# A change to a kernel

A Trainium2 kernel in raw Bass. Each change is traced through the code before it is run; then its result is given, and at the end why.

## The inputs

From the reference program:

~~~python
D_MODEL = 1024
BATCH = 1
SEQ = 256
DEPTH = 1
POOL_WIDTH = D_MODEL // 2
POOL_WINDOWS = (2, 4, 8, 16)
N_POOL_GROUPS = len(POOL_WINDOWS)
POOL_GROUP = POOL_WIDTH // N_POOL_GROUPS
N_HEADS = 8
HEAD_DIM = 64
ATTN_WIDTH = N_HEADS * HEAD_DIM
MOBA_BLOCK = 256
MOBA_TOPK = 3
Q_CHUNK = 32
D_FF = 4 * D_MODEL
N_BRANCHES = 2
IN_WIDTH = POOL_WIDTH + 3 * ATTN_WIDTH + N_BRANCHES * D_MODEL
EPS = 1e-6
NEG = -1e30
DEPTH_2 = 2
MIX_WIDTH = D_MODEL
CONV_WIDTH = MIX_WIDTH // 2
ATT_WIDTH = MIX_WIDTH - CONV_WIDTH
N_ATT_HEADS = ATT_WIDTH // HEAD_DIM
N_CONV_GROUPS = CONV_WIDTH // HEAD_DIM
CONV_K = 3
N_MEM = 256
N_XHEADS = 4
XHEAD_DIM = D_MODEL // N_XHEADS
D_FF_2 = 2816
Q_BLOCK = 128
IN_COLS = 3 * CONV_WIDTH + 3 * ATT_WIDTH + N_ATT_HEADS
SPLITS = [CONV_WIDTH, 2 * CONV_WIDTH, 3 * CONV_WIDTH,
          3 * CONV_WIDTH + ATT_WIDTH, 3 * CONV_WIDTH + 2 * ATT_WIDTH,
          3 * CONV_WIDTH + 3 * ATT_WIDTH]
_drawn_inputs = setup_inputs
def setup_inputs(seed=0):
    out = dict(first_inputs(seed))
    for name, value in second_inputs(seed + 1).items():
        if name != "x":
            out[name + "_2"] = value
    return out
def setup_inputs(seed=0):
    import zlib
    import numpy as np
    out = dict(_drawn_inputs(seed))
    spreads = {}
    factors = {'b_gate': 8.0,
     'pool_scale': 2.986,
     'norm_mix_post': 2.843,
     'norm_mlp_pre': 3.272,
     'norm_mlp_post': 3.352,
     'g_xattn_2': 7.108,
     'g_mem_2': 4.807}
    for name, (base, spread) in spreads.items():
        noise = np.random.default_rng([zlib.crc32(name.encode()), seed]).standard_normal(out[name].shape)
        drawn = base * np.exp(spread * noise) if base else spread * noise
        out[name] = __import__('jax').numpy.asarray(drawn.astype(out[name].dtype))
    for name, factor in factors.items():
        out[name] = (out[name] * factor).astype(out[name].dtype)
    return out
~~~

## The kernel

This version passes the check below. Parts that the changes do not touch are left out, as marked.

~~~python
from contextlib import ExitStack
import numpy as np
import concourse.bass as bass
from concourse import mybir
F32 = mybir.dt.float32
F32R = mybir.dt.float32r
ALU = mybir.AluOpType
ACT = mybir.ActivationFunctionType
AX = mybir.AxisListType
P = 128
D = 1024
S = 256
TOK = S // P
KT = D // P
BT = KT // 2
HEADS, DH = 8, 64
# ... lines 17 to 29 left out
TRI = 3 * P
# ... lines 31 to 37 left out
LAYER = 2 * FFN + MID
TOTAL = B1_UNITS + LAYERS * LAYER
AHEAD = TOTAL + 2
assert LAYER % RING == 0 and MID % RING == 0 and FFN % RING == 0
C_MIXPRE, C_MLPPRE, C_PSCALE, C_B1 = 0, 8, 16, 20
# ... lines 43 to 62 stand in the diff
    def __init__(self, sem, names):
        self.sem, self.names, self.at = sem, names, 0
        assert len(set(names)) == len(names), names
    def upto(self, name, layer=0):
        return layer * len(self.names) + self.names.index(name) + 1
# ... lines 68 to 75 left out
def program(nc, x, mem, stream, cols, consts, sel, poolmat, poolw, gate_bias, post_gain, final_gain, out):
    with ExitStack() as ctx:
        def sb(name, shape, dt=F32):
            return ctx.enter_context(nc.sbuf_tensor(name, shape, dt))
# ... lines 80 to 87 left out
        xT = sb("xT", [P, KT, 2, S], F32R)
        xT_hi, xT_lo = xT[:, :, 0, :], xT[:, :, 1, :]
        raw = sb("raw", [P, RING, UNIT])
        w_hi, w_lo = sb("w_hi", [P, RING, UNIT], F32R), sb("w_lo", [P, RING, UNIT], F32R)
        sT_hi, sT_lo = sb("sT_hi", [P, 8, S], F32R), sb("sT_lo", [P, 8, S], F32R)
        cst = sb("cst", [P, P + TRI + TRI + S])
        ident = cst[:, 0:P]
        negdist = cst[:, P:P + TRI]
        mask = cst[:, P + TRI:P + 2 * TRI]
        upto = cst[:, P + 2 * TRI:P + 2 * TRI + S]
        sel_r = sb("sel_r", [P, HEADS, P], F32R)
        ones = sb("ones", [P, 2])
        consts2 = sb("consts2", [P, 4, 2])
        colsA = sb("colsA", [P, C_B1 + LAYERS * L_COLS])
        colsL = sb("colsL", [P, L_COLS])
        gfin = sb("gfin", [P, D])
        scratch = sb("scratch", [P, D])
        stat = sb("stat", [P, 6, 6])
        soft = sb("soft", [P, 2, 16])
        inv_row = sb("inv_row", [P, S])
        inv_sq, inv_mem = sb("inv_sq", [P, S]), sb("inv_mem", [P, S])
# ... lines 109 to 115 stand in the diff
        k_hi = spread("k_hi", [P, KT, S])
        qk_tok = sb("qk_tok", [P, 2, TOK, 512])
        v_tok = sb("v_tok", [P, TOK, 512])
        qkT = sb("qkT", [P, 2, 4, S])
        Pb = sb("Pb", [P, 4, 512])
        p_hi = spread("p_hi", [P, XH, 512])
        PTb = sb("PTb", [P, 4, 512])
        v_hi = spread("v_hi", [P, TOK, D])
        cu = sb("cu", [P, 2, TOK, 512])
        p_lo = spread("p_lo", [P, XH, 512])
        zb_tok = sb("zb_tok", [P, TOK, 512])
        uT = sb("uT", [P, 4, 2 + S])
        accT = sb("accT", [P, 4, S])
        k_lo = spread("k_lo", [P, KT, S])
        kTx = sb("kTx", [P, KT, S])
        v_lo = spread("v_lo", [P, TOK, D])
        Vx = sb("Vx", [P, TOK, D])
        q_tok, k_tok = qk_tok[:, 0], qk_tok[:, 1]
        qT, kT = qkT[:, 0], qkT[:, 1]
        zcT = cu[:, 0].rearrange("p t n -> p (t n)").rearrange("p (c n) -> p c n", c=4)
        ysum, osum = zcT[:, 0, :], zcT[:, 1, :]
        zbT = zb_tok[:, :, :].rearrange("p t n -> p (t n)").rearrange("p (c n) -> p c n", c=4)
# ... lines 138 to 144 stand in the diff
        gates = [None] * 4
        gates[0] = kTx[:, 0:4, :].rearrange("p k n -> p (k n)").rearrange("p (t n) -> p t n", t=TOK)
        gates[1] = kTx[:, 4:8, :].rearrange("p k n -> p (k n)").rearrange("p (t n) -> p t n", t=TOK)
        gates[2] = Vx[:, 0, :].rearrange("p (t n) -> p t n", t=TOK)
        gates[3] = Vx[:, 1, :].rearrange("p (t n) -> p t n", t=TOK)
        gbias = cu[:, :, :, :].rearrange("p a t n -> p (a t n)")
        p_tok = PTb[:, 0:2, :]
        yT = PTb[:, 2:4, :].rearrange("p a n -> p (a n)").rearrange("p (c n) -> p c n", c=4)
        pmat = zb_tok[:, :, :].rearrange("p t n -> p (t n)")
        pmat2 = uT[:, :, :].rearrange("p c n -> p (c n)")
        pw = Pb[:, 0, :].rearrange("p (g n) -> p g n", g=4)
        alibi = [accT[:, :, :].rearrange("p c n -> p (c n)"), pmat]
        m_tok = Pb[:, :, :].rearrange("p a n -> p (a n)").rearrange("p (t n) -> p t n", t=TOK)
        gpost = qk_tok[:, :, :, :].rearrange("p a t n -> p (a t n)")
        relu = Pb[:, 0:2, :]
        up_whole, up_part = PTb[:, 0:2, :], PTb[:, 2:4, :]
        sq = Pb[:, 2:4, :].rearrange("p a (k n) -> p (a k) n", k=2)
        sel_in = Vx[:, 0, :].rearrange("p (h n) -> p h n", h=HEADS)
        out_tok = Vx
        ps = ctx.enter_context(nc.psum_tensor("ps", [P, 8, 512], F32))
# ... lines 165 to 194 left out
        b_pe, b_act, b_dve = Steps(sem("b_pe"), B1_PE), Steps(sem("b_act"), B1_ACT), Steps(sem("b_dve"), B1_DVE)
        l_pe, l_act, l_dve = Steps(sem("l_pe"), L_PE), Steps(sem("l_act"), L_ACT), Steps(sem("l_dve"), L_DVE)
# ... lines 197 to 227 left out
        def two_banks(b):
            return ps[:, b:b + 2, :].rearrange("p b (k n) -> p (b k) n", k=2)
# ... lines 230 to 281 left out
        def _(pe):
# ... lines 283 to 370 left out
            def flipped(r3, c, part, banks, tiles=None, half_sem=None):
# ... lines 372 to 403 left out
                else:
                    if tiles is not None:
                        pe.wait_ge(turn_lo, tiles + BT)
                    for f in range(4):
                        for k in range(4):
                            last = one(k, f)
                        if f == 1 and half_sem is not None:
# ... lines 411 to 458 left out
            def turn(src, banks, wait=None):
                for k in range(KT):
                    if wait is not None:
# ... lines 462 to 480 left out
            def turn_mem(half):
                if half == 0:
                    pe.wait_ge(mem_in, 32)
                for k in range(4 * half, 4 * half + 4):
                    for t in range(TOK):
                        last = nc.tensor.transpose(ps[:, 2 + (k % 4) // 2, (k % 2) * S + t * P:(k % 2) * S + (t + 1) * P],
                                                   mem_tok[:, t, k * P:(k + 1) * P], ident)
                last.then_inc(mem_T, 1)
            def scores(hp, forget):
                for t, (o0, nk) in enumerate(((0, P), (P, S))):
                    for e in range(2):
                        rows = slice(e * DH, e * DH + DH)
                        last = mm(ps[:, 4 + e, o0:o0 + nk], qT[rows, hp, t * P:(t + 1) * P], kT[rows, hp, 0:nk],
                                  t == 0, not forget and t == 1)
                if forget:
                    for t, (o0, nk) in enumerate(((0, P), (P, S))):
                        for e in range(2):
                            rows = slice(e * DH, e * DH + DH)
                            last = mm(ps[:, 4 + e, o0:o0 + nk], sel_r[rows, 2 * hp + e, :], cT[rows, 0:nk], False, t == 1)
                return last
            def prob_turn(hp):
                for e in range(2):
                    for b in range(3):
                        last = nc.tensor.transpose(ps[:, 4 + e, b * P:(b + 1) * P],
# ... lines 505 to 512 stand in the diff
                        last = mm(ps[e * DH:(e + 1) * DH, 7, q0:S], v_tok[:, t, h * DH:(h + 1) * DH],
                                  PTb[:, 2 * (hp % 2) + e, p0:p1], t == 0, t == 1)
                return last
            A, B, N, U = (0, 1), (2, 3), (4, 5, 6, 7), (0, 1, 2, 3)
            BB = lambda n: b_dve.upto(n)
# ... lines 518 to 520 left out
            for t in range(TOK):
                pe.wait_ge(x_in[t], 16)
                for k in range(KT):
                    last = nc.tensor.transpose(ps[:, N[k // 2], (k % 2) * S + t * P:(k % 2) * S + (t + 1) * P],
                                               res[:, t, k * P:(k + 1) * P], ident)
# ... lines 526 to 532 left out
            pe.wait_ge(b_act.sem, b_act.upto("p"))
            pe.wait_ge(pool_in, 48)
            for g in range(4):
                o = ps[:, 6 + g // 2, (g % 2) * S:(g % 2) * S + S]
                pm = pmat if g < 2 else pmat2
                o0 = (g % 2) * TRI
# ... lines 539 to 545 left out
            pe.wait_ge(b_dve.sem, BB("yT"))
            for g in range(4):
                last = mm(ps[:, 4 + g // 2, (g % 2) * S:(g % 2) * S + S], pw[:, g, :], yT[:, g, :], True, True)
            last.then_inc(b_pe.sem, b_pe.one("pool_mix"))
            flipped(0, 5, 1, A)
            pe.wait_ge(b_dve.sem, BB("qT"))
            wide(0, 6, 0, B)
            wide(0, 7, 1, B)
            for i in range(8):
                hp = i // 2
                if i == 2:
                    pe.wait_ge(b_act.sem, b_act.upto("v"))
                if i == 0:
                    pe.wait_ge(b_dve.sem, BB("kT"))
                if i in (4, 6):
                    pe.wait_ge(b_dve.sem, BB(f"gate{hp - 2}"))
                wide(0, 8 + i, i % 2, (A, B)[hp % 2])
                if i % 2 == 0:
                    if hp:
                        pe.wait_ge(b_dve.sem, BB(f"PT{hp - 1}"))
# ... lines 566 to 572 stand in the diff
                pe.wait_ge(b_dve.sem, BB("PT3"))
                values(3).then_inc(b_pe.sem, b_pe.one("PV3"))
            tall(0, 16, 0, 0, True, False, sT_hi, sT_lo, between=values3, by_half=True)
            tall(0, 17, 2, 0, False, True, sT_hi, sT_lo)
            pe.wait_ge(b_dve.sem, BB("oT_lo3"))
            tall(0, 18, 4, 4, True, False, sT_hi, sT_lo)
            tall(0, 19, 6, 4, False, True, sT_hi, sT_lo)
            for q in range(4):
                pe.wait_ge(b_dve.sem, BB(f"mh{q}"))
# ... lines 582 to 587 left out
            def up(r3, c, jr, j, tiles=None):
                if tiles is not None:
# ... lines 590 to 618 left out
            for l in range(LAYERS):
# ... lines 620 to 651 left out
                def wait_act(n):
                    pe.wait_ge(l_act.sem, l_act.upto(n, l))
                def wait_dve(n):
                    pe.wait_ge(l_dve.sem, l_dve.upto(n, l))
# ... lines 656 to 671 left out
                wait_dve("qT")
                wide(L3, m0 + 5, 0, A)
                wide(L3, m0 + 6, 1, A)
                wait_dve("kT")
                flipped(L3, m0 + 7, 0, B)
                flipped(L3, m0 + 8, 1, B)
                wait_dve("cT")
# ... lines 679 to 685 stand in the diff
                values(0).then_inc(l_pe.sem, l_pe.one("PV0"))
# ... lines 687 to 693 stand in the diff
                values(1).then_inc(l_pe.sem, l_pe.one("PV1"))
                scores(2, True).then_inc(l_pe.sem, l_pe.one("S2"))
# ... lines 696 to 709 stand in the diff
                values(3).then_inc(l_pe.sem, l_pe.one("PV3"))
                wait_dve("KT0")
                wide(L3, m0 + 17, 0, A)
                wide(L3, m0 + 18, 1, A)
                wait_dve("KT1")
                wide(L3, m0 + 19, 0, B)
                wide(L3, m0 + 20, 1, B)
                wait_dve("V0")
                for i, row in enumerate((ysum, osum)):
# ... lines 719 to 721 left out
                last.then_inc(l_pe.sem, l_pe.one("ssq"))
                wait_dve("ycT_lo")
                wait_dve("oT_lo3")
                tall(L3, m0 + 21, 0, 4, True, False, sT_hi, sT_lo)
                tall(L3, m0 + 22, 2, 4, False, True, sT_hi, sT_lo)
                wait_dve("ssq")
                wait_act("V1")
                tall(L3, m0 + 23, 4, 0, True, False, sT_hi, sT_lo)
                tall(L3, m0 + 24, 6, 0, False, True, sT_hi, sT_lo)
# ... lines 731 to 737 left out
                wait_dve("v_lo")
                def x_scores(h):
                    if h == 0:
                        wait_dve("xq_lo0")
# ... lines 742 to 793 left out
        def _(act):
            copy, square, exp = ACT.Copy, ACT.Square, ACT.Exp
            def round_unit(r3, c, width=UNIT):
# ... lines 797 to 799 left out
                nc.scalar.activation(w_hi[:, slot(c), 0:width], raw[:, slot(c), 0:width], copy).then_inc(unit_hi, 1)
# ... lines 801 to 814 left out
            def squares(src, tile, before):
                for t in range(TOK):
# ... lines 817 to 822 left out
                    nc.scalar.activation(out_, ap, square, accum_out=stat[:, tile, t:t + 1]).then_inc(sums, 1)
            def product_squares(i, last_unit, before):
                for q in range(4):
# ... lines 826 to 830 left out
                    nc.scalar.activation(scratch[:, 0:512], ps[:, 4 + q, :], square, scale=D ** -0.5,
                                         accum_out=part[:, q:q + 1]).then_inc(sums, 1)
            def keep_mem(half):
                act.wait_ge(mem_T, half + 1)
                for a in range(2):
                    last = nc.scalar.activation(mem_tok[:, a, half * 512:half * 512 + 512], ps[:, 2 + a, :], copy)
                last.then_inc(mem_ready, 1)
            def probs(hp):
                for e in range(2):
                    h = 2 * hp + e
                    for t, (o0, nk) in enumerate(((0, P), (P, S))):
                        pr = Pb[:, 2 * (hp % 2) + e, o0:o0 + nk]
# ... lines 843 to 852 stand in the diff
            def used(r3, c):
                act.wait_ge(unit_used, upto_unit(r3, c))
            def projected(banks, dst, tile):
                for t in range(TOK):
                    last = nc.scalar.activation(dst(t), ps[:, banks[t], :], copy, scale=rs(tile, t))
# ... lines 858 to 860 left out
            def wait_pe1(n):
                act.wait_ge(b_pe.sem, b_pe.upto(n))
            def wait_dve1(n):
                act.wait_ge(b_dve.sem, b_dve.upto(n))
            def did1(ins, n):
                ins.then_inc(b_act.sem, b_act.one(n))
            act.wait_ge(set_ready, 1)
            nc.scalar.activation(scratch[:, 0:2], ones[:], copy).then_inc(table_ready, 1)
# ... lines 869 to 871 left out
            for k in range(4):
                if k == 2:
                    act.wait_ge(unit_landed[0], 16)
                nc.scalar.activation(w_hi[:, 0, k * 512:(k + 1) * 512], raw[:, 0, k * 512:(k + 1) * 512],
                                     copy).then_inc(first_hi if k < 3 else unit_hi, 1)
# ... lines 877 to 891 left out
            nc.scalar.activation(sel_r[0:DH], sel_in[0:DH], copy).then_inc(sel_ready, 1)
            nc.scalar.activation(sel_r[DH:P], sel_in[0:DH], copy).then_inc(sel_ready, 1)
            wait_pe1("pool_mix")
            for g in range(4):
                last = nc.scalar.activation(sT_hi[:, g, :], ps[:, 4 + g // 2, (g % 2) * S:(g % 2) * S + S], copy,
                                            scale=colsA[:, C_PSCALE + g:C_PSCALE + g + 1])
            did1(last, "ypT_hi")
# ... lines 899 to 901 left out
            used(0, 7)
            did1(projected(B, lambda t: v_tok[:, t, :], T_FFN), "v")
            round_unit(0, 10)
            for hp in range(PAIRS):
# ... lines 906 to 924 stand in the diff
            act.dma_start(gpost, post_gain).then_inc(gpost_in, 16)
            round_unit(0, 20)
            round_unit(0, 21)
            wait_dve1("m1")
# ... lines 929 to 940 left out
            def sq_round(jr, j, tile):
                act.wait_ge(sq_ready, jr + j + 1)
                nc.scalar.activation(sT_hi[:, tile:tile + 4, :], sq, copy).then_inc(sq_hi, 1)
            def half_cross(r3, c, jr, j, half, b=0):
# ... lines 945 to 950 left out
                nc.scalar.activation(tiles2(up_part[:, half, :]), cross_of(b + 2 * half), copy).then_inc(half_crossed, 1)
# ... lines 952 to 981 left out
            for l in range(LAYERS):
                L3 = l * (LAYER // 3)
                def wait_pe(n):
                    act.wait_ge(l_pe.sem, l_pe.upto(n, l))
                def wait_dve(n):
                    act.wait_ge(l_dve.sem, l_dve.upto(n, l))
                def did(ins, n):
                    ins.then_inc(l_act.sem, l_act.one(n))
                def ffn(which, base):
# ... lines 991 to 1001 left out
                    def hid_round(jr, j, k0=0):
                        act.wait_ge(hid_ready, fb + jr + (f0 + j + 1))
                        nc.scalar.activation(sT_hi[:, k0:k0 + 2, :], hid, copy).then_inc(hid_hi, 1)
                    def gate_crossing(jr, j, b=0):
# ... lines 1006 to 1008 left out
                        nc.scalar.activation(gate_cross, cross_of(b), copy).then_inc(gate_crossed, 1)
                    def up_crossing(r3, c, jr, j, b=0):
# ... lines 1011 to 1013 left out
                        nc.scalar.activation(up_cross, cross_of(b + 2), copy).then_inc(up_crossed, 1)
# ... lines 1015 to 1052 left out
                def unit(i):
                    round_unit(L3, m0 + i)
# ... lines 1055 to 1060 left out
                nc.scalar.activation(forget_cols(w_hi, m0 + 4)[:, :, 0:HEADS], forget_raw(m0 + 4), copy).then_inc(unit_hi, 1)
# ... lines 1062 to 1064 left out
                wait_dve("fabs")
                did(nc.scalar.activation(f_exp[0:HEADS], f_abs[0:HEADS], exp, scale=-1.0), "fexp")
                act.wait_ge(l_act.sem, l_act.upto("fexp", l))
                did(nc.scalar.activation(f_ln[0:HEADS], f_exp[0:HEADS], ACT.Ln, bias=1.0), "fln")
# ... lines 1069 to 1071 left out
                unit(9)
                wait_dve("cum")
                nc.scalar.activation(cT[DH:DH + HEADS, :], f_cum[0:HEADS], copy)
                did(nc.scalar.activation(cT[0:HEADS, :], f_cum[0:HEADS], copy), "cT_hi")
                unit(10)
# ... lines 1077 to 1114 stand in the diff
                    last = nc.scalar.activation(sT_hi[:, c, :], accT[:, c, :], copy, scale=colsL[:, L_CONV + c:L_CONV + c + 1])
# ... lines 1116 to 1124 stand in the diff
                did(nc.scalar.activation(k_hi[:], kTx[:], copy), "k_hi")
                unit(22)
                used(L3, m0 + 20)
                did(projected(B, lambda t: Vx[:, t, 512:1024], T_MEM), "V1")
                unit(23)
                wait_pe("ssq")
                act.wait_ge(l_act.sem, l_act.upto("V1", l))
                did(nc.scalar.activation(v_hi[:], Vx[:], copy), "v_hi")
                for i in range(24, 27):
                    unit(i)
                turn_round(turns_before(l, 3), N, colsL[:, L_XAT:L_XAT + KT])
                unit(27)
                wait_dve("osum")
# ... lines 1138 to 1140 left out
                did(nc.scalar.activation(sT_hi[:, 0:4, :], two_banks(0), copy, scale=XDH ** -0.5), "xq_hi0")
# ... lines 1142 to 1144 left out
                did(nc.scalar.activation(sT_hi[:, 4:6, :], tiles_of(2), copy, scale=XDH ** -0.5), "xq_hi1")
                used(L3, m0 + 28)
                did(nc.scalar.activation(sT_hi[:, 6:8, :], tiles_of(3), copy, scale=XDH ** -0.5), "xq_hi2")
# ... lines 1148 to 1177 left out
            for t, done in enumerate((fin_first, fin_act)):
# ... lines 1179 to 1181 left out
                nc.scalar.activation(o, o, copy, scale=rs(T_MIX, t)).then_inc(done, 1)
# ... lines 1183 to 1185 left out
        def _(dve):
            sub, mul, add, mx = ALU.subtract, ALU.mult, ALU.add, ALU.max
# ... lines 1188 to 1192 left out
            def rest(dst, src, hi, gain=None):
                if gain is None:
                    return nc.vector.tensor_tensor(dst, src, hi.bitcast(F32), sub)
                return stt(out=dst, in0=src, scalar=gain, in1=hi.bitcast(F32), op0=mul, op1=sub)
            def turn_rest(before, banks, gain, bs=range(BT)):
                for b in bs:
# ... lines 1199 to 1202 left out
                    else:
                        for k in (2 * b, 2 * b + 1):
                            last = rest(xT_lo[:, k, :], src[:, k % 2, :], xT_hi[:, k, :], gain[:, k:k + 1])
# ... lines 1206 to 1208 left out
            def projected(banks, dst, tile):
                for t in range(TOK):
                    last = nc.vector.tensor_scalar(dst(t), ps[:, banks[t], :], rs(tile, t), None, mul)
                return last
            def maxima(hp, bias):
                for e in range(2):
                    h = 2 * hp + e
                    for t, (o0, nk) in enumerate(((0, P), (P, S))):
                        last = nc.vector.tensor_tensor_reduce(
                            out=Pb[:, 2 * (hp % 2) + e, o0:o0 + nk], in0=ps[:, 4 + e, o0:o0 + nk],
                            in1=bias(e)[:, o0:o0 + nk], scale=-1.0, scalar=BIG, op0=add, op1=ALU.min,
                            accum_out=soft[:, 0, 8 * t + h:8 * t + h + 1])
                return last
            def pair(ap, hp):
# ... lines 1223 to 1238 stand in the diff
            def wait_act1(n):
                dve.wait_ge(b_act.sem, b_act.upto(n))
            def wait_own1(n):
                dve.wait_ge(b_dve.sem, b_dve.upto(n))
            def did1(ins, n):
                ins.then_inc(b_dve.sem, b_dve.one(n))
# ... lines 1245 to 1248 left out
            def over(row, n):
                return row[:, :].unsqueeze(1).to_broadcast([P, n, S])
# ... lines 1251 to 1268 left out
            did1(nc.vector.tensor_copy(yT, two_banks(6)), "yT")
            used(0, 3)
            did1(stt(out=qT, in0=two_banks(2), scalar=DH ** -0.5, in1=over(inv_row, 4), op0=mul, op1=mul), "qT")
            rest_unit(0, 6)
            wait_act1("ypT_hi")
            for g in range(4):
                last = rest(sT_lo[:, g, :], two_banks(4)[:, g, :], sT_hi[:, g, :], colsA[:, C_PSCALE + g:C_PSCALE + g + 1])
            did1(last, "ypT_lo")
            rest_unit(0, 7)
            used(0, 5)
            did1(nc.vector.tensor_tensor(kT, two_banks(0), over(inv_row, 4), mul), "kT")
            rest_unit(0, 8)
            rest_unit(0, 9)
            rest_unit(0, 10)
# ... lines 1283 to 1293 stand in the diff
                    dve.wait_ge(sums, 4)
                for t in range(TOK):
# ... lines 1296 to 1313 stand in the diff
            wait_act1("sig3")
            used(0, 17)
            for half in range(2):
                for t in range(TOK):
                    last = nc.vector.tensor_tensor(m_tok[:, t, half * 512:half * 512 + 512], gates[half][:, t, :],
                                                   ps[:, 2 * half + t, :], mul)
            did1(last, "m1")
            rest_unit(0, 20)
            wait_own1("m1")
            for q in range(4):
# ... lines 1324 to 1328 left out
                did1(nc.vector.tensor_tensor(PTb[:, q, :], gates[2 + half][:, t, :], ps[:, 4 + q, :], mul), f"m2q{q}")
                wait_own1(f"m2q{q}")
                mq = m_tok[:, t, half * 512:half * 512 + 512]
                did1(nc.vector.tensor_tensor(mq, mq, PTb[:, q, :], add), f"mh{q}")
# ... lines 1333 to 1335 left out
            def post_norm(n, gain, name, before):
# ... lines 1337 to 1340 left out
                def onto(q):
                    half, t = divmod(q, TOK)
                    r = res[:, t, half * 512:half * 512 + 512]
                    stt(out=r, in0=Pb[:, q, :], scalar=rs(T_MIX, t), in1=r, op0=mul, op1=add).then_inc(res_ready, 1)
# ... lines 1345 to 1367 left out
            def squared(jr, j):
                if j or not isinstance(jr, int):
                    dve.wait_ge(sq_lo, jr + j)
                for half in range(2):
                    dve.wait_ge(half_summed, 2 * (jr + j) + half + 1)
                    stt(out=tiles2(relu[:, half, :]), in0=tiles2(up_whole[:, half, :]), scalar=0.0, in1=inv_both, op0=mx,
                        op1=mul).then_inc(relu_ready, 1)
                dve.wait_ge(relu_ready, 2 * (jr + j + 1))
                r = relu.rearrange("p a (k n) -> p (a k) n", k=2)
                nc.vector.tensor_tensor(sq, r, r, mul).then_inc(sq_ready, 1)
            def sq_rest(jr, j, tile):
                dve.wait_ge(sq_hi, jr + j + 1)
                rest(sT_lo[:, tile:tile + 4, :], sq, sT_hi[:, tile:tile + 4, :]).then_inc(sq_lo, 1)
# ... lines 1381 to 1412 left out
            def gained(q):
# ... lines 1414 to 1417 left out
                nc.vector.tensor_tensor(out_tok[:, t, cs], res[:, t, cs], gfin[:, cs], mul).then_inc(fin_gain, 1)
            for l in range(LAYERS):
                L3 = l * (LAYER // 3)
                def wait_pe(n):
                    dve.wait_ge(l_pe.sem, l_pe.upto(n, l))
                def wait_act(n):
                    dve.wait_ge(l_act.sem, l_act.upto(n, l))
                def wait_own(n):
                    dve.wait_ge(l_dve.sem, l_dve.upto(n, l))
                def did(ins, n):
                    ins.then_inc(l_dve.sem, l_dve.one(n))
                def onto_res(i, last_unit, base, scale):
                    for q in range(4):
# ... lines 1431 to 1436 left out
                        stt(out=r, in0=ps[:, base + q, :], scalar=scale(t), in1=r, op0=mul, op1=add).then_inc(res_ready, 1)
                        if i == 4 and l == LAYERS - 1 and q < 2:
                            gained(q)
                def ffn(which, base):
# ... lines 1441 to 1445 left out
                    def gate_in(jr, j, inv=None, b=0):
# ... lines 1447 to 1452 left out
                        nc.vector.tensor_tensor(gate_scaled, gate_sum, inv_both, mul).then_inc(gate_by_rms, 1)
                    def hidden(jr, j, b=0):
# ... lines 1455 to 1461 left out
                        stt(out=hid, in0=up_sum, scalar=0.5, in1=gate_act, op0=mul, op1=mul).then_inc(hid_ready, 1)
                    def hid_rest(jr, j, k0=0):
                        dve.wait_ge(hid_hi, fb + jr + (f0 + j + 1))
                        rest(sT_lo[:, k0:k0 + 2, :], hid, sT_hi[:, k0:k0 + 2, :]).then_inc(hid_lo, 1)
# ... lines 1466 to 1492 left out
                def unit(i):
                    rest_unit(L3, m0 + i)
# ... lines 1495 to 1499 left out
                did(nc.vector.tensor_tensor(inv_sq[:], inv_row[:], inv_row[:], mul), "inv_sq")
# ... lines 1501 to 1510 left out
                did(nc.vector.tensor_tensor(kT, two_banks(2), over(inv_row, 4), mul), "kT")
# ... lines 1512 to 1514 left out
                did(nc.vector.tensor_tensor(f_lo[hi], ps[lo, 4, 0:S], inv_row[lo, :], mul), "f_lo")
                did(nc.vector.tensor_tensor(f_hi[hi], ps[hi, 4, 0:S], inv_row[hi, :], mul), "f_hi")
                wait_own("f_hi")
                did(stt(out=f_all[hi], in0=f_hi[hi], scalar=bcol[hi], in1=f_lo[hi], op0=add, op1=add), "f")
                wait_own("f")
                did(stt(out=f_abs[hi], in0=f_all[hi], scalar=-1.0, in1=f_all[hi], op0=mul, op1=mx), "fabs")
                unit(7)
                wait_act("fln")
                did(stt(out=f_neg[hi], in0=f_all[hi], scalar=0.0, in1=f_ln[hi], op0=ALU.min, op1=sub, reverse1=True), "logf")
                wait_own("logf")
                did(nc.vector.tensor_tensor_scan(f_cum[hi], ones[hi, 0:1].to_broadcast([HEADS, S]), f_neg[hi], 0.0, mul, add),
                    "cum")
                unit(8)
                unit(9)
                wait_act("cT_hi")
                nc.vector.tensor_tensor(cT[DH + F_LOW:DH + F_LOW + HEADS, :], f_cum[hi], cT[hi, :].bitcast(F32), sub)
                did(nc.vector.tensor_tensor(cT[lo, :], f_cum[hi], cT[hi, :].bitcast(F32), sub), "cT")
                unit(10)
                def masked(hp):
                    return maxima(hp, lambda e: mask)
# ... lines 1535 to 1545 stand in the diff
                wait_act("zc")
                wait_own("inv_sq")
                did(nc.vector.tensor_tensor(zcT, zcT, over(inv_sq, 4), mul), "zcs")
# ... lines 1549 to 1574 stand in the diff
                        w = colsL[:, L_WCONV + 4 * tap + c:L_WCONV + 4 * tap + c + 1]
                        src = uT[:, c, tap:tap + S]
                        if tap == 0:
                            last = nc.vector.tensor_scalar(accT[:, c, :], src, w, None, mul)
# ... lines 1579 to 1592 stand in the diff
                used(L3, m0 + 14)
# ... lines 1594 to 1616 stand in the diff
                did(nc.vector.tensor_tensor(accT[:, :, :], accT[:, :, :], zbT, mul), "y")
                unit(18)
                wait_act("yc_hi")
                wait_own("y")
# ... lines 1621 to 1628 stand in the diff
                wait_act("oT_hi3")
# ... lines 1630 to 1636 stand in the diff
                did(projected(A, lambda t: Vx[:, t, 0:512], T_MEM), "V0")
                unit(21)
                wait_act("k_hi")
                did(rest(k_lo[:], kTx[:], k_hi[:]), "k_lo")
                unit(22)
                wait_pe("ssq")
                nc.vector.tensor_copy(stat[:, T_CONV, 0:2], ps[:, 0, 0:4:2])
                did(nc.vector.tensor_copy(stat[:, T_ATT, 0:2], ps[:, 0, 4:8:2]), "ssq")
                unit(23)
                wait_act("v_hi")
                did(rest(v_lo[:], Vx[:], v_hi[:]), "v_lo")
# ... lines 1648 to 1650 left out
                for half in range(2):
                    for t in range(TOK):
                        r = res[:, t, half * 512:half * 512 + 512]
                        last = stt(out=r, in0=ps[:, 4 + 2 * half + t, :], scalar=rs(T_CONV, t), in1=r, op0=mul, op1=add)
                did(last, "resconv")
                wait_own("resconv")
# ... lines 1657 to 1659 left out
                for i in range(26, 31):
                    unit(i)
                    if i == 28:
                        wait_act("xq_hi0")
# ... lines 1664 to 1676 left out
                def x_norm(h):
# ... lines 1678 to 1680 left out
                    for t in range(TOK):
                        pr = Pb[:, h, t * S:(t + 1) * S]
# ... lines 1683 to 1707 left out
            stt(out=out_tok[:, 0, 512:D], in0=res[:, 0, 512:D], scalar=rs(T_MIX, 0), in1=gfin[:, 512:D], op0=mul,
                op1=mul).then_inc(fin_first, 1)
            dve.wait_ge(fin_gain, 3)
            dve.wait_ge(post_rstd, post_done(2, 1))
            nc.vector.tensor_scalar(out_tok[:, 1, 512:D], out_tok[:, 1, 512:D], rs(T_MIX, 1), None, mul).then_inc(fin_dve, 1)
        @block.gpsimd
        def _(pool):
            nc.gpsimd.memset(ones[:], 1.0).then_inc(set_ready, 1)
            nc.gpsimd.memset(cT[:].bitcast(F32), 0.0).then_inc(set_ready, 1)
# ... lines 1717 to 1731 left out
            for hp in range(PAIRS):
                if hp == 1:
                    pool.wait_ge(b_pe.sem, b_pe.upto("pool_mean"))
                if hp >= 2:
                    pool.wait_ge(b_dve.sem, b_dve.upto(f"soft{hp - 2}"))
# ... lines 1737 to 1756 left out
            for l in range(LAYERS):
                pool.wait_ge(turn_lo, turns_before(l, 0))
                nc.gpsimd.tensor_copy(colsL[:], colsA[:, bass.ds(l * L_COLS + C_B1, L_COLS)]).then_inc(cols_ready, 1)
                for i, (tile, n_sum, width) in enumerate((
                        (T_FFN, 0, D), (T_MIX, 1, D), (T_ATT, None, 512), (T_CONV, None, 512), (T_XAT, 2, D), (T_FFN, 3, D))):
                    if n_sum is None:
                        pool.wait_ge(l_dve.sem, l_dve.upto("ssq", l))
# ... lines 1764 to 1808 left out
def _constants():
# ... lines 1810 to 1815 left out
    upto = ok.T[0:P, :].astype(np.float32)
# ... lines 1817 to 1858 left out
~~~

## The check

Each version is built for the chip and then run in the instruction-level simulator with its race detector on. The run must end, and the outputs must be finite and agree with the reference within bounds. A version can fail by a data race, a semaphore race, a deadlock, NaN or inf, wrong values, a read of memory that it has not written, or a refusal by the build. The simulator fills memory that was never written with NaN and refuses most reads of bytes that still belong to an earlier tile. The race detector takes semaphore waits and drains, with what follows from them, as order. Queue order serves between TensorE's matmuls and transposes, except in the row-tile case below; on another engine it does not order a compute instruction's write after an earlier compute instruction's read, whatever the distance. It also counts as data races, when nothing orders them, two engines on one PSUM bank and 32-partition quadrant, reads included; two matmuls from different row tiles of one tiling mode into one bank and quadrant; and two Pool instructions in which different Q7 cores both read or both write the same 16 partitions, the cores being counted from each operand's start partition. A wait on an engine's compute instruction covers its earlier compute instructions. Most reads of SBUF or PSUM bytes last written under another tensor's name are refused, padding included.

## Change 1, to the kernel above

~~~diff
--- before.py
+++ after.py
@@ -43,20 +43,20 @@
 L_FFN1, L_MIX, L_MEM, L_XAT, L_FFN2, L_CONV, L_ATT, L_WCONV, L_BF, L_COLS = 0, 8, 16, 24, 32, 40, 44, 48, 60, 68
 B1_PE = ["pool_mean", "pool_mix", "S0", "PT0", "PV0", "S1", "PT1", "PV1", "S2", "PT2",
          "PV2", "S3", "PT3", "PV3"]
-B1_ACT = ["p", "ypT_hi", "v", "exp0", "R0", "exp1", "oT_hi0", "R1", "exp2", "oT_hi1", "R2", "exp3", "oT_hi2",
-          "sig0", "sig1", "sig2", "sig3", "R3", "oT_hi3"]
-B1_DVE = ["yT", "qT", "ypT_lo", "kT", "soft0", "gate0", "rinv0", "rb0", "PT0", "O0", "soft1", "gate1", "rinv1", "rb1", "PT1", "oT_lo0",
-          "O1", "soft2", "gate2", "rinv2", "rb2", "PT2", "oT_lo1", "O2", "soft3", "gate3", "rinv3", "rb3", "PT3", "oT_lo2", "O3", "oT_lo3",
+B1_ACT = ["p", "ypT_hi", "v", "exp0", "oT_hi0", "exp1", "oT_hi1", "exp2", "oT_hi2", "exp3",
+          "sig0", "sig1", "sig2", "sig3", "oT_hi3"]
+B1_DVE = ["yT", "qT", "ypT_lo", "kT", "soft0", "rinv0", "pn0", "gate0", "PT0", "soft1", "rinv1", "pn1", "oT_lo0", "gate1", "PT1",
+          "soft2", "rinv2", "pn2", "oT_lo1", "gate2", "PT2", "soft3", "rinv3", "pn3", "oT_lo2", "gate3", "PT3", "oT_lo3",
           "m1", "m2q0", "mh0", "m2q1", "mh1", "m2q2", "mh2", "m2q3", "mh3", "postmixa", "postmixb", "postmlpa", "postmlpb"]
 L_PE = ["S0", "PT0", "PV0", "S1", "PT1", "PV1", "S2", "PT2", "PV2", "S3", "PT3", "PV3", "ssq",
         "XQ2", "SX0", "SX1", "SX2", "PX0", "SX3", "PX1", "PX2", "PX3"]
-L_ACT = ["fexp", "fln", "v", "cT_hi", "zc", "exp0", "R0", "exp1", "oT_hi0", "R1", "zb", "exp2", "oT_hi1", "R2", "exp3", "oT_hi2",
-         "yc_hi", "ysq", "R3", "oT_hi3", "osq", "k_hi", "V1", "v_hi", "xq_hi0", "xq_hi1", "xq_hi2",
+L_ACT = ["fexp", "fln", "v", "cT_hi", "zc", "exp0", "oT_hi0", "osq0", "exp1", "oT_hi1", "osq1", "exp2", "zb", "oT_hi2", "osq2", "exp3",
+         "yc_hi", "ysq", "oT_hi3", "osq3", "k_hi", "V1", "v_hi", "xq_hi0", "xq_hi1", "xq_hi2",
          "xexp0", "xexp1", "PX0", "xexp2", "PX1", "xexp3", "PX2", "PX3"]
-L_DVE = ["inv_sq", "qT", "bcol", "kT", "f_lo", "f_hi", "f", "fabs", "logf", "cum", "cT", "pad", "soft0", "rinv0", "rb0", "PT0",
-         "zcs", "u", "O0", "soft1", "rinv1", "rb1", "PT1", "oT_lo0", "O1", "soft2", "rinv2", "rb2", "PT2", "oT_lo1", "cv0", "KT0", "O2", "soft3",
-         "zbs", "cv1", "rinv3", "rb3", "PT3", "oT_lo2", "cv2", "y", "ycT_lo", "O3", "KT1", "oT_lo3", "ysum", "osum", "V0", "k_lo", "ssq", "v_lo",
-         "resconv", "xq_lo0", "xq_lo1", "xq_lo2",
+L_DVE = ["inv_sq", "qT", "bcol", "kT", "f_lo", "f_hi", "f", "fabs", "logf", "cum", "cT", "pad", "soft0", "rinv0", "pn0", "PT0",
+         "zcs", "u", "soft1", "rinv1", "pn1", "oT_lo0", "PT1", "soft2", "rinv2", "pn2", "oT_lo1", "PT2", "cv0", "KT0",
+         "soft3", "rinv3", "pn3", "oT_lo2", "zbs", "cv1", "PT3", "cv2", "y", "ycT_lo", "KT1", "oT_lo3", "ysum", "osum", "V0", "k_lo",
+         "ssq", "v_lo", "resconv", "xq_lo0", "xq_lo1", "xq_lo2",
          "xm0", "xneg0", "xm1", "xneg1", "xr0", "xn0", "xm2", "xneg2", "xr1", "xn1", "PX0", "xm3", "xneg3", "xr2", "xn2", "PX1",
          "xr3", "xn3", "PX2", "PX3"]
 class Steps:
@@ -109,7 +109,6 @@
         part = sb("part", [P, 4])
         xmax = sb("xmax", [P, 2, 8])
         rinv = sb("rinv", [P, 16])
-        pair_inv = sb("pair_inv", [P, S])
         bcol = sb("bcol", [P, 1])
         bpick = sb("bpick", [P, HEADS])
         cT = sb("cT", [P, S], F32R)
@@ -138,7 +137,7 @@
         mem_tok = kTx[:, :, :].rearrange("p k n -> p (k n)").rearrange("p (t n) -> p t n", t=TOK)
         f_lo, f_hi, f_all, f_abs, f_exp, f_ln, f_neg, f_cum = (
             PTb[:, i // 2, (i % 2) * S:(i % 2) * S + S] for i in range(8))
-        o_pair, ysq = (a.rearrange("p t n -> p (t n)").rearrange("p (c n) -> p c n", c=4) for a in (q_tok, k_tok))
+        ysq = k_tok.rearrange("p t n -> p (t n)").rearrange("p (c n) -> p c n", c=4)
         osq = scratch[:].rearrange("p (c n) -> p c n", c=4)
         gate_sum, gate_act, up_sum, hid = (tiles2(Pb[:, i, :]) for i in range(4))
         gate_scaled, gate_cross, up_cross = (tiles2(PTb[:, i, :]) for i in range(3))
@@ -505,8 +504,6 @@
                                                    Pb[:, 2 * (hp % 2) + e, b * P:(b + 1) * P], ident)
                 return last
             def values(hp):
-                for t in range(TOK):
-                    nc.tensor.transpose(ps[:, 7, S + t * P:S + (t + 1) * P], pair_inv[:, t * P:(t + 1) * P], ident)
                 for t, (q0, p0, p1) in enumerate(((0, 0, S), (P, S, TRI))):
                     for e in range(2):
                         h = 2 * hp + e
@@ -566,7 +563,7 @@
                         values(hp - 1).then_inc(b_pe.sem, b_pe.one(f"PV{hp - 1}"))
                     scores(hp, False).then_inc(b_pe.sem, b_pe.one(f"S{hp}"))
                 else:
-                    pe.wait_ge(b_act.sem, b_act.upto(f"exp{hp}"))
+                    pe.wait_ge(b_dve.sem, BB(f"pn{hp}"))
                     prob_turn(hp).then_inc(b_pe.sem, b_pe.one(f"PT{hp}"))
             pe.wait_ge(b_dve.sem, BB("gate2"))
             def values3():
@@ -679,7 +676,7 @@
                 scores(0, True).then_inc(l_pe.sem, l_pe.one("S0"))
                 wait_act("v")
                 flipped(L3, m0 + 9, 0, A)
-                wait_act("exp0")
+                wait_dve("pn0")
                 prob_turn(0).then_inc(l_pe.sem, l_pe.one("PT0"))
                 flipped(L3, m0 + 10, 1, A)
                 wait_dve("PT0")
@@ -687,7 +684,7 @@
                 scores(1, True).then_inc(l_pe.sem, l_pe.one("S1"))
                 wait_act("zc")
                 flipped(L3, m0 + 11, 0, B)
-                wait_act("exp1")
+                wait_dve("pn1")
                 prob_turn(1).then_inc(l_pe.sem, l_pe.one("PT1"))
                 flipped(L3, m0 + 12, 1, B)
                 wait_dve("PT1")
@@ -696,14 +693,15 @@
                 tl = turns_before(l, 2)
                 wait_dve("u")
                 flipped(L3, m0 + 13, 0, A, tiles=tl)
-                wait_act("exp2")
+                wait_dve("pn2")
                 prob_turn(2).then_inc(l_pe.sem, l_pe.one("PT2"))
                 flipped(L3, m0 + 14, 1, A, tiles=tl)
                 wait_dve("PT2")
                 values(2).then_inc(l_pe.sem, l_pe.one("PV2"))
                 scores(3, True).then_inc(l_pe.sem, l_pe.one("S3"))
+                wait_act("zb")
                 flipped(L3, m0 + 15, 0, B)
-                wait_act("exp3")
+                wait_dve("pn3")
                 prob_turn(3).then_inc(l_pe.sem, l_pe.one("PT3"))
                 flipped(L3, m0 + 16, 1, B)
                 wait_dve("PT3")
@@ -843,10 +841,8 @@
                         last = nc.scalar.activation(pr, pr, exp, scale=-1.0, bias=soft[:, 0, 8 * t + h:8 * t + h + 1],
                                                     accum_out=soft[:, 1, 8 * t + h:8 * t + h + 1])
                 return last
-            def inverse_row():
-                return nc.scalar.activation(pair_inv[:], ps[:, 7, S:2 * S], copy)
             def turned_values(hp, gain):
-                return nc.scalar.activation(sT_hi[:, 4 + hp, :], o_pair[:, hp, :], copy,
+                return nc.scalar.activation(sT_hi[:, 4 + hp, :], ps[:, 7, 0:S], copy,
                                             scale=1.0 if gain is None else gain[:, hp:hp + 1])
             A, B, N, U = (0, 1), (2, 3), (4, 5, 6, 7), (0, 1, 2, 3)
             res_t = lambda t: res[:, t, :]
@@ -906,19 +902,14 @@
                 round_unit(0, 11 + 2 * hp)
                 if hp:
                     wait_pe1(f"PV{hp - 1}")
-                    did1(inverse_row(), f"R{hp - 1}")
+                    did1(turned_values(hp - 1, None), f"oT_hi{hp - 1}")
                 wait_dve1(f"soft{hp}")
                 did1(probs(hp), f"exp{hp}")
-                if hp:
-                    wait_dve1(f"O{hp - 1}")
-                    did1(turned_values(hp - 1, None), f"oT_hi{hp - 1}")
                 round_unit(0, 12 + 2 * hp)
             for i in range(4):
                 wait_dve1(f"gate{i}")
                 did1(nc.scalar.activation(gates[i], gates[i], ACT.Sigmoid), f"sig{i}")
             wait_pe1("PV3")
-            did1(inverse_row(), "R3")
-            wait_dve1("O3")
             did1(turned_values(3, None), "oT_hi3")
             round_unit(0, 19)
             wait_dve1("oT_lo3")
@@ -1077,38 +1068,33 @@
                 used(L3, m0 + 8)
                 did(nc.scalar.activation(zcT, two_banks(2), copy), "zc")
                 unit(11)
-                def row_in(hp):
+                def values_in(hp):
                     wait_pe(f"PV{hp}")
-                    did(inverse_row(), f"R{hp}")
-                def values_in(hp):
-                    wait_dve(f"O{hp}")
                     did(turned_values(hp, colsL[:, L_ATT:L_ATT + 4]), f"oT_hi{hp}")
+                    did(nc.scalar.activation(osq[:, hp, :], ps[:, 7, 0:S], square), f"osq{hp}")
                 wait_dve("soft0")
                 did(probs(0), "exp0")
                 unit(12)
                 unit(13)
-                row_in(0)
+                values_in(0)
                 wait_dve("soft1")
                 did(probs(1), "exp1")
-                values_in(0)
                 unit(14)
                 used(L3, m0 + 12)
                 if l:
                     act.wait_ge(mem_in, 48)
                 turn_round(turns_before(l, 2), None, colsL[:, L_MEM:L_MEM + KT], range(0, 2))
-                row_in(1)
+                values_in(1)
                 turn_round(turns_before(l, 2), None, colsL[:, L_MEM:L_MEM + KT], range(2, 4))
-                did(nc.scalar.activation(zbT, two_banks(2), copy), "zb")
                 wait_dve("soft2")
                 did(probs(2), "exp2")
-                values_in(1)
+                did(nc.scalar.activation(zbT, two_banks(2), copy), "zb")
                 unit(15)
                 unit(16)
                 unit(17)
-                row_in(2)
+                values_in(2)
                 wait_dve("soft3")
                 did(probs(3), "exp3")
-                values_in(2)
                 unit(18)
                 wait_dve("y")
                 for c in range(4):
@@ -1116,9 +1102,7 @@
                 did(last, "yc_hi")
                 did(nc.scalar.activation(ysq, accT[:, :, :], square), "ysq")
                 unit(19)
-                row_in(3)
                 values_in(3)
-                did(nc.scalar.activation(osq, o_pair, square), "osq")
                 unit(20)
                 unit(21)
                 wait_dve("osum")
@@ -1223,16 +1207,18 @@
                 return ap.rearrange("p (t h) -> p t h", t=2)[:, :, 2 * hp:2 * hp + 2]
             def inverse_sums(hp):
                 return nc.vector.reciprocal(pair(rinv[:], hp), pair(soft[:, 1, :], hp))
-            def inverse_wide(hp):
-                dst = pair_inv[:].rearrange("p (t e d) -> p t e d", t=2, e=2)
-                return nc.vector.tensor_copy(dst, pair(rinv[:], hp).unsqueeze(3).to_broadcast([P, 2, 2, DH]))
+            def divided(hp):
+                for e in range(2):
+                    h = 2 * hp + e
+                    for t, (o0, nk) in enumerate(((0, P), (P, S))):
+                        pr = Pb[:, 2 * (hp % 2) + e, o0:o0 + nk]
+                        last = nc.vector.tensor_scalar(pr, pr, rinv[:, 8 * t + h:8 * t + h + 1], None, mul)
+                return last
             def probs_T(hp):
                 a = 2 * (hp % 2)
                 return nc.vector.tensor_copy(PTb[:, a:a + 2, 0:TRI], ps[:, 4:6, 0:TRI])
-            def values_out(hp):
-                return nc.vector.tensor_tensor(o_pair[:, hp, :], ps[:, 7, 0:S], pair_inv[:], mul)
             def values_rest(hp, gain):
-                return rest(sT_lo[:, 4 + hp, :], o_pair[:, hp, :], sT_hi[:, 4 + hp, :], None if gain is None else gain[:, hp:hp + 1])
+                return rest(sT_lo[:, 4 + hp, :], ps[:, 7, 0:S], sT_hi[:, 4 + hp, :], None if gain is None else gain[:, hp:hp + 1])
             A, B, N, U = (0, 1), (2, 3), (4, 5, 6, 7), (0, 1, 2, 3)
             def wait_pe1(n):
                 dve.wait_ge(b_pe.sem, b_pe.upto(n))
@@ -1283,11 +1269,14 @@
             dve.wait_ge(gbias_in, 16)
             for hp in range(PAIRS):
                 wait_pe1(f"S{hp}")
-                if hp:
-                    wait_act1(f"R{hp - 1}")
-                    did1(values_out(hp - 1), f"O{hp - 1}")
                 dve.wait_ge(alibi_ready, hp + 1)
                 did1(maxima(hp, lambda e: alibi[hp % 2][:, e * TRI:(e + 1) * TRI]), f"soft{hp}")
+                wait_act1(f"exp{hp}")
+                did1(inverse_sums(hp), f"rinv{hp}")
+                wait_own1(f"rinv{hp}")
+                did1(divided(hp), f"pn{hp}")
+                if hp:
+                    did1(values_rest(hp - 1, None), f"oT_lo{hp - 1}")
                 rest_unit(0, 11 + 2 * hp)
                 used(0, 9 + 2 * hp)
                 if hp == 0:
@@ -1296,18 +1285,9 @@
                     last = stt(out=gates[hp][:, t, :], in0=ps[:, (A, B)[hp % 2][t], :], scalar=rs(T_FFN, t),
                                in1=gbias[:, hp * 512:(hp + 1) * 512], op0=mul, op1=add)
                 did1(last, f"gate{hp}")
-                wait_act1(f"exp{hp}")
-                did1(inverse_sums(hp), f"rinv{hp}")
-                wait_own1(f"rinv{hp}")
-                did1(inverse_wide(hp), f"rb{hp}")
                 wait_pe1(f"PT{hp}")
                 did1(probs_T(hp), f"PT{hp}")
-                if hp:
-                    wait_act1(f"oT_hi{hp - 1}")
-                    did1(values_rest(hp - 1, None), f"oT_lo{hp - 1}")
                 rest_unit(0, 12 + 2 * hp)
-            wait_act1("R3")
-            did1(values_out(3), "O3")
             wait_act1("oT_hi3")
             did1(values_rest(3, None), "oT_lo3")
             rest_unit(0, 19)
@@ -1535,11 +1515,11 @@
                 wait_pe("S0")
                 did(nc.vector.memset(uT[:, :, 0:2], 0.0), "pad")
                 did(masked(0), "soft0")
-                unit(11)
                 wait_act("exp0")
                 did(inverse_sums(0), "rinv0")
                 wait_own("rinv0")
-                did(inverse_wide(0), "rb0")
+                did(divided(0), "pn0")
+                unit(11)
                 wait_pe("PT0")
                 did(probs_T(0), "PT0")
                 unit(12)
@@ -1549,26 +1529,28 @@
                 used(L3, m0 + 10)
                 wait_own("zcs")
                 did(nc.vector.tensor_tensor(uT[:, :, 2:2 + S], two_banks(0), zcT, mul), "u")
-                wait_act("R0")
                 wait_pe("S1")
-                did(values_out(0), "O0")
                 did(masked(1), "soft1")
-                unit(13)
                 wait_act("exp1")
                 did(inverse_sums(1), "rinv1")
                 wait_own("rinv1")
-                did(inverse_wide(1), "rb1")
+                did(divided(1), "pn1")
+                wait_act("oT_hi0")
+                did(values_rest(0, colsL[:, L_ATT:L_ATT + 4]), "oT_lo0")
+                unit(13)
                 wait_pe("PT1")
                 did(probs_T(1), "PT1")
-                wait_act("oT_hi0")
-                did(values_rest(0, colsL[:, L_ATT:L_ATT + 4]), "oT_lo0")
                 unit(14)
                 turn_rest(turns_before(l, 2), None, colsL[:, L_MEM:L_MEM + KT], range(0, 2))
-                wait_act("R1")
                 wait_pe("S2")
-                did(values_out(1), "O1")
                 did(masked(2), "soft2")
                 turn_rest(turns_before(l, 2), None, colsL[:, L_MEM:L_MEM + KT], range(2, 4))
+                wait_act("exp2")
+                did(inverse_sums(2), "rinv2")
+                wait_own("rinv2")
+                did(divided(2), "pn2")
+                wait_act("oT_hi1")
+                did(values_rest(1, colsL[:, L_ATT:L_ATT + 4]), "oT_lo1")
                 unit(15)
                 def conv(tap):
                     for c in range(4):
@@ -1579,14 +1561,8 @@
                         else:
                             last = stt(out=accT[:, c, :], in0=src, scalar=w, in1=accT[:, c, :], op0=mul, op1=add)
                     return last
-                wait_act("exp2")
-                did(inverse_sums(2), "rinv2")
-                wait_own("rinv2")
-                did(inverse_wide(2), "rb2")
                 wait_pe("PT2")
                 did(probs_T(2), "PT2")
-                wait_act("oT_hi1")
-                did(values_rest(1, colsL[:, L_ATT:L_ATT + 4]), "oT_lo1")
                 unit(16)
                 wait_own("u")
                 did(conv(0), "cv0")
@@ -1594,23 +1570,21 @@
                 if l == 0:
                     dve.wait_ge(mem_saved, 16)
                 did(nc.vector.tensor_tensor(kTx[:, 0:4, :], two_banks(0), over(inv_mem, 4), mul), "KT0")
-                wait_act("R2")
                 wait_pe("S3")
-                did(values_out(2), "O2")
                 did(masked(3), "soft3")
+                wait_act("exp3")
+                did(inverse_sums(3), "rinv3")
+                wait_own("rinv3")
+                did(divided(3), "pn3")
+                wait_act("oT_hi2")
+                did(values_rest(2, colsL[:, L_ATT:L_ATT + 4]), "oT_lo2")
                 unit(17)
                 wait_act("zb")
                 did(nc.vector.tensor_tensor(zbT, zbT, over(inv_row, 4), mul), "zbs")
                 wait_own("cv0")
                 did(conv(1), "cv1")
-                wait_act("exp3")
-                did(inverse_sums(3), "rinv3")
-                wait_own("rinv3")
-                did(inverse_wide(3), "rb3")
                 wait_pe("PT3")
                 did(probs_T(3), "PT3")
-                wait_act("oT_hi2")
-                did(values_rest(2, colsL[:, L_ATT:L_ATT + 4]), "oT_lo2")
                 wait_own("cv1")
                 did(conv(2), "cv2")
                 wait_own("cv2")
@@ -1621,8 +1595,6 @@
                 for c in range(4):
                     last = rest(sT_lo[:, c, :], accT[:, c, :], sT_hi[:, c, :], colsL[:, L_CONV + c:L_CONV + c + 1])
                 did(last, "ycT_lo")
-                wait_act("R3")
-                did(values_out(3), "O3")
                 used(L3, m0 + 16)
                 did(nc.vector.tensor_tensor(kTx[:, 4:8, :], two_banks(2), over(inv_mem, 4), mul), "KT1")
                 unit(19)
@@ -1630,7 +1602,7 @@
                 did(values_rest(3, colsL[:, L_ATT:L_ATT + 4]), "oT_lo3")
                 wait_act("ysq")
                 did(nc.vector.tensor_reduce(ysum, ysq.rearrange("p c n -> p n c"), AX.X, add), "ysum")
-                wait_act("osq")
+                wait_act("osq3")
                 did(nc.vector.tensor_reduce(osum, osq.rearrange("p c n -> p n c"), AX.X, add), "osum")
                 unit(20)
                 used(L3, m0 + 18)
~~~

### Trace

1. The diff, hunk by hunk.
 - Name lists: `R*`, `O*` and `rb*` go; `pn*`, `osq0`..`osq3` come. `zb` moves after `exp2`, and `oT_lo*` and `gate*` move.
 - `pair_inv` (1 KiB per partition) and `o_pair` are removed.
 - `values`: the two transposes into bank 7 columns 256..511 go.
 - PE: `prob_turn` now waits on DVE `pn`; a `zb` wait is added before unit m0+15.
 - ACT: `inverse_row` goes; `turned_values` reads `ps[:, 7, 0:S]`. In the layers `values_in` also squares bank 7 into `osq[:, hp, :]`.
 - DVE: `divided` scales `Pb` in place; `values_rest` reads bank 7 directly.
 - Block 1 and layer schedules on ACT and DVE follow these moves; `osum` waits on `osq3`.

2. Do the name lists match what is issued? Block 1 DVE per pair issues soft, rinv, pn, (oT_lo of the previous pair), gate, PT, then `oT_lo3`; the list reads the same. Block 1 ACT issues exp0, oT_hi0, exp1, oT_hi1, exp2, oT_hi2, exp3, sig0..3, oT_hi3, also the same. Layer ACT: zc, exp0, oT_hi0, osq0, exp1, oT_hi1, osq1, exp2, zb, oT_hi2, osq2, exp3, yc_hi, ysq, oT_hi3, osq3, k_hi. Layer DVE: pad, soft0, rinv0, pn0, PT0, zcs, u, soft1, rinv1, pn1, oT_lo0, PT1, soft2, rinv2, pn2, oT_lo1, PT2, cv0, KT0, soft3, rinv3, pn3, oT_lo2, zbs, cv1, PT3, cv2, y, ycT_lo, KT1, oT_lo3. Both equal their lists.

3. Is the arithmetic kept? `rinv[:, 8*t+h]` is the reciprocal of the row sum of query tile t, head h, and `pr` spans `o0:o0+nk` with queries on partitions. Scaling a row before the transpose equals dividing the output later. Both `turned_values` and `osq` then see normalized values, and `osq` still squares without the gain. The fp32 `tensor_scalar` with a [P,1] pointer scalar, SBUF to SBUF and in place on the identical pattern, is an ordinary form.

4. `Pb` and `rinv` ordering. ACT writes `Pb` in `probs`; DVE waits `exp{hp}`, writes `rinv`, waits its own `rinv{hp}`, then divides. PE waits `pn{hp}` before `prob_turn`. The next write of the same half is `maxima(hp+2)`; by then DVE has waited `PT{hp}`, which covers the transposes and, through them, `pn{hp}`. Ordered at pairs 0/2 and 1/3.

5. Can block 1 deadlock? Pair 0: PE issues S0 and unit 9, then waits `pn0`; DVE does soft0; ACT exp0; DVE pn0, rest 11, gate0 after unit 9; PT0 arrives; rest 12. Pair 1: PE does unit 10, values(0), S1, unit 11 (rested in pair 0), then waits `pn1`. ACT needs PV0 and soft1 and has both. Pair 3: PE does unit 14, values(2), S3, unit 15 (rested in pair 2), waits `pn3`; ACT takes PV2, soft3, exp3. `gate3` precedes PT3, and values3 waits PT3. No cycle among the printed waits; the slot waits inside `round_unit` are left out.

6. Bank 7 in block 1. ACT `oT_hi{hp-1}` reads it after `PV{hp-1}`. DVE `oT_lo{hp-1}` has no explicit oT_hi wait in the loop any more, but it follows `wait_act1(f"exp{hp}")`, and exp{hp} is later on ACT, so the wait covers oT_hi{hp-1}. PE `values(1)` waits PT1, which lies after oT_lo0 on DVE; values(3) waits PT3, after oT_lo2. The last pair has `wait_act1("oT_hi3")`, and no second ACT read follows. The next users of bank 7, `tall(0, 18, 4, ...)` and its partner, follow the wait on `oT_lo3`. Sound.

7. Layer PE and ACT progress. DVE does soft0, waits exp0, issues pn0, then rests unit 11, which PE needs only after PT0. `exp1` needs PV0, which needs PT0. `exp2` needs PV1 and soft2. The moved `zb` reads banks 2 and 3 after exp2, and `wait_act("zb")` now stands before `flipped(L3, m0 + 15, 0, B)` overwrites them. `exp3` follows PV2 and soft3. No cycle appears.

8. `osq` lies in `scratch` and is now filled from pair 0 on. The printed ACT users of that buffer are `squares` and `product_squares`; neither stands between `osq0` and the `osum` wait in the printed layer lines. Left-out lines might mention it, but nothing shown conflicts.

9. Bank 7 in the layers has two ACT reads per pair: `oT_hi{hp}` and then `osq{hp}`. Is the DVE read ordered after both? Pair 0: DVE waits `exp1` before `oT_lo0`; ACT issues osq0 before exp1, so both reads are covered. Pair 1: exp2 follows osq1. Pair 2: exp3 follows osq2.

10. Pair 3 has no later exp. ACT ends with `unit(19)`, `values_in(3)`, `unit(20)`. The first instruction of `values_in(3)` is `did(turned_values(3, ...), "oT_hi3")`, the second `activation(osq[:, 3, :], ps[:, 7, 0:S], square)` with `osq3`. DVE runs `unit(19)`, `wait_act("oT_hi3")`, then `did(values_rest(3, ...), "oT_lo3")`, whose first input is `ps[:, 7, 0:S]`. The semaphore value awaited is one short of osq3.

11. Could another edge order osq3 against oT_lo3? DVE's unit 19 waits on an ACT rounding issued before `values_in(3)`. Its KT1 waits on PE. `wait_act("osq3")` stands after oT_lo3, behind ysum. In the other direction ACT has no wait between oT_hi3 and osq3 that could name oT_lo3, and osq3 needs only PV3. So a ScalarE read and a VectorE read, both of bank 7, all four quadrants, columns 0..255, are released together. The Trainium skill's PSUM page states that ScalarE read with VectorE read on one bank and quadrant collides even though both only read. Before the change both engines read `o_pair` in SBUF here, where two reads were harmless.

12. Later bank 7 use: `tall` for m0+23 and m0+24 waits DVE `ssq`, issued after `osum`, which waited `osq3`. That place is ordered.

13. Weighing: names, arithmetic, `Pb` reuse and progress close. The last pair of each layer leaves ACT `osq3` and DVE `oT_lo3` unordered on bank 7, independent of timing in a detector that takes waits and drains, with what follows from them, as order. The forecast is a data race as a PSUM bank conflict, first met in layer 0.

Verdict before the run: it fails with a data race (chance of passing: 4 in 100).

### Result

The version failed with a data race.

~~~text
PsumBankConflict: PSUM bank conflict (core 0): DVE READ(ps) and the earlier Activation READ(ps) both use PSUM bank 7, partitions 0-31, and nothing orders them: the earlier instruction is Activation instruction #323 and engine DVE is only synchronized with Activation instructions through #322.
Prior Instruction I-7095 : ACT Activation out=[dt.float32@scratch_set+768:[[1024, 128], [1, 256]]] in=[dt.float32@ps_set+3584:[[4096, 128], [1, 256]], 0, 1, 0] func=ActivationFunctionType.Square  update:S[l_act]++1
Current Instruction I-8528 : DVE TensorScalarPtr wait:S[l_act]>=19 out=[dt.float32r@sT_lo_set+1792:[[2048, 128], [1, 256]]] in=[dt.float32@ps_set+3584:[[4096, 128], [1, 256]], dt.float32@colsL_set+47:[[68, 128], [1, 1]], dt.float32@sT_hi_set+1792:[[2048, 128], [1, 256]]] op0=AluOpType.mult reverse0=False op1=AluOpType.subtract reverse1=False apply_transpose=False is_tensor_scalar_addr=False is_scalar_tensor_tensor=True is_tensor_tensor_scan=False negate_second_output=False  update:S[l_dve]++1
~~~

## Trying a fix

Steps 10 and 11 found this. I-7095 is the `Square` writing `osq[:, 3, :]`, Activation #323; I-8528 is `values_rest(3, ...)`. In `L_ACT`, `oT_hi3` is entry 19 and `osq3` entry 20, so `S[l_act]>=19` covers only through #322. The DVE wait must name `osq3`.

~~~diff
--- before.py
+++ after.py
@@ -1599,5 +1599,5 @@
                 did(nc.vector.tensor_tensor(kTx[:, 4:8, :], two_banks(2), over(inv_mem, 4), mul), "KT1")
                 unit(19)
-                wait_act("oT_hi3")
+                wait_act("osq3")
                 did(values_rest(3, colsL[:, L_ATT:L_ATT + 4]), "oT_lo3")
                 wait_act("ysq")
~~~

Waiting for count 20 puts both ScalarE reads of bank 7 before `oT_lo3`, and still covers `oT_hi3`. `osq3` needs only `PV3` and earlier ACT work, so no cycle arises; the later `osq3` wait becomes redundant. Pairs 0 to 2 are covered by `exp1` to `exp3`. The remaining risk is a hidden fault behind the left-out uses of `scratch`. A pass is likely. Chance of passing: 90 in 100.

The patched version passed the check.

The run confirms that ordering the last pair's DVE read after `osq3` clears the conflict and that no further fault shows in the check; the patched version was not run on a chip. The patch cures the fault. It gives up the overlap of the Square with `values_rest(3, ...)`, which share bank 7, and keeps the rest of the change. The `scratch` risk rested on left-out lines; no fault showed there.

## Why change 1 failed

The deciding rule is in the check and in the Trainium skill's PSUM page: accesses of two engines to one bank and quadrant that nothing orders conflict, reads included. That page measured ScalarE against VectorE reads on trn2: `PSUM_COLLISION`, with mostly wrong data for colliding readers. A chip is exposed whenever the two overlap; this kernel was not run on one.

The trace in hindsight. The forecast was right, by the right cause. Step 10 decided it, and step 9's clearing of pairs 0 to 2 agrees with the code.

Step 12 is false: "Later bank 7 use: `tall` for m0+23 and m0+24". `resconv` reads `ps[:, 4 + 2 * half + t, :]`, so the calls with fourth argument 4, m0+21 and m0+22, likely fill banks 4 to 7 first (the body of `tall` is left out). They are ordered by the earlier PE `wait_dve("V0")`, because V0 follows `osum`, which waits `osq3`.

Step 8, step 11 on unit 19 and step 5 on slots rest partly on left-out lines. For the simulator, the pass of the patched version settles the doubts of steps 8 and 5, and the message ("only synchronized with Activation instructions through #322") settles that of step 11. Step 8's list of printed ACT users of `scratch` is also incomplete: the start-up `nc.scalar.activation(scratch[:, 0:2], ones[:], copy)` writes it too, and the definition of `out_` in `squares` is left out. The start-up write precedes the layers on ACT, so it does not stand between `osq0` and the `osum` wait.

To carry over. When a change moves reads of two engines from an SBUF copy to one PSUM bank and quadrant, check that waits, in one direction or the other, order every access of the one engine against every access of the other. Here DVE's wait had to cover the last ScalarE read, not only the first. Check the last pair separately, because no wait of a next pair covers it.
